# A change to a kernel

A Trainium2 kernel in Tile for eight cores. Each change is traced through the code before it is run; then its result is given, and at the end why.

## The inputs

From the reference program:

~~~python
D_MODEL = 1024
BATCH = 1
SEQ = 1024
DEPTH = 1
D_PLE = 256
RET_HEAD_DIM = 128
RET_WIDTH = D_MODEL // 2
RET_HEADS = RET_WIDTH // RET_HEAD_DIM
RET_CHUNK = 128
RWKV_HEAD_DIM = 64
RWKV_WIDTH = D_MODEL - RET_WIDTH
RWKV_HEADS = RWKV_WIDTH // RWKV_HEAD_DIM
DECAY_LORA = 64
AAA_LORA = 64
GATE_LORA = 128
D_FF = ((8 * D_MODEL + 3 * 256 - 1) // (3 * 256)) * 256
RET_COLS = 4 * RET_WIDTH
RWKV_COLS = 3 * RWKV_WIDTH + DECAY_LORA + AAA_LORA + GATE_LORA
IN_COLS = RET_COLS + RWKV_COLS
NORM_EPS = 1e-6
RET_GN_EPS = 1e-5
RWKV_GN_EPS = 64e-5
kernel_name = "hybrid_retention_rwkv7_parallel_heads"
_first_inputs = setup_float32
_narrow_inputs = setup_float32
~~~

The reference program's inputs, by name, type and shape, before any split over the cores:

~~~text
x: bfloat16 [1, 1024, 1024]
p: bfloat16 [1, 1, 1024, 256]
norm_mix_w: bfloat16 [1, 1024]
w_in: bfloat16 [1, 1024, 3840]
ret_norm_w: bfloat16 [1, 512]
rw_mu: bfloat16 [1, 1792]
rw_w0: bfloat16 [1, 512]
rw_w2: bfloat16 [1, 64, 512]
rw_a0: bfloat16 [1, 512]
rw_a2: bfloat16 [1, 64, 512]
rw_g2: bfloat16 [1, 128, 512]
rw_k_k: bfloat16 [1, 512]
rw_k_a: bfloat16 [1, 512]
rw_r_k: bfloat16 [1, 8, 64]
rw_ln_w: bfloat16 [1, 512]
rw_ln_b: bfloat16 [1, 512]
w_o: bfloat16 [1, 1024, 1024]
norm_ffn_w: bfloat16 [1, 1024]
w_gate: bfloat16 [1, 1024, 2816]
w_up: bfloat16 [1, 1024, 2816]
w_down: bfloat16 [1, 2816, 1024]
norm_ple_w: bfloat16 [1, 1024]
w_ple_gate: bfloat16 [1, 1024, 1024]
w_ple_up: bfloat16 [1, 256, 1024]
final_norm_w: bfloat16 [1024]
~~~

## The kernel

This version passes the check below. Parts that the changes do not touch are left out, as marked.

~~~python
from contextlib import ExitStack
import numpy as np
import ml_dtypes
import concourse.bass as bass
from concourse import mybir
from concourse.libnrt import PhysicalAddress
from concourse.replica_groups import get_dma_mask_from_physical, logical_to_physical_core_id
BF = mybir.dt.bfloat16
F32 = mybir.dt.float32
ALU = mybir.AluOpType
ACT = mybir.ActivationFunctionType
ALL8 = ("core_a", "core_b", "hbm")
# ... lines 13 to 28 left out
def _constants():
    bf = ml_dtypes.bfloat16
    i = np.arange(128)
    ident = np.eye(128, dtype=np.float32)
# ... lines 33 to 36 left out
    le = (i[:, None] <= i[None, :]).astype(np.float32)
# ... lines 38 to 60 left out
def kernel(tc, ins, outs):
    nc = tc.nc
    out = outs[0]
    V, S, G, PE, SP = nc.vector, nc.scalar, nc.gpsimd, nc.tensor, nc.sync
    pid = nc.partition_id()
# ... lines 66 to 70 left out
    def mm(o, l, r, start=True, stop=True, skip=False):
        return PE.matmul(o, lhsT=l, rhs=r, start=start, stop=stop, skip_group_check=skip)
    chain = []
    def wdma(o, i, window=2):
        ins_ = SP.dma_start(out=o, in_=i)
        if len(chain) >= window:
            tc.add_manual_dep(
                ins_.ins,
                chain[-window].ins.name,
                mybir.DependencyInfo(mybir.DependencyClass.Sync, mybir.DependencyReason.DATA),
                reason="prefetch window",
            )
        chain.append(ins_)
        return ins_
    wpool = tc.sbuf_pool(name="weights", bufs=1, side="right")
    pool = tc.sbuf_pool(name="keep", bufs=1)
    with wpool as wp, pool as kp, ExitStack() as wu_stack, tc.psum_pool(name="ps1", bufs=1) as pp:
# ... lines 88 to 92 left out
        vr = kp.tile([19, 128], BF, name="vr")
# ... lines 94 to 102 left out
        ident = pack[:, 0:128]
        rotm = pack[:, 128:256]
        lt = pack[:, 256:384]
        le = pack[:, 384:512]
# ... lines 107 to 115 left out
        with tc.sbuf_pool(name="p1", bufs=1) as p1, ExitStack() as pm_stack:
# ... lines 117 to 119 left out
            w3 = pm.tile([128, 8, 128], BF, name="w3")
# ... lines 121 to 123 left out
            wgate = p1.tile([128, 8, 512], BF, name="wgate")
# ... lines 125 to 132 left out
            lnb = p1.tile([128, 64], BF, name="lnb")
            rnw = p1.tile([128, 512], BF, name="rnw")
            win = ins["w_in"][0].rearrange("(k p) c -> p k c", p=128)
            manual = ExitStack()
            manual.enter_context(tc.manual_schedule(engines={mybir.EngineType.PE, mybir.EngineType.Activation, mybir.EngineType.DVE, mybir.EngineType.Pool}))
# ... lines 138 to 143 left out
            sq0 = pm.tile([128, 1024], BF, name="sq0", tag="e2", bufs=4)
# ... lines 145 to 148 left out
            def twice(n):
                return vr[n : n + 1, :].rearrange("o (h f) -> o h f", h=2)
            def dup(v):
                return v.unsqueeze(1).broadcast_to([1, 2, 64])
            SP.dma_start(out=w5[:], in_=win[:, :, 3584:3712])
            SP.dma_start(out=w4[:, :, 0:64], in_=win[:, :, bass.ds(2048 + pid * 64, 64)])
            SP.dma_start(out=w4[:, :, 64:128], in_=win[:, :, bass.ds(2560 + pid * 64, 64)])
            wdma(wgate[:, 0:6], win[:, 0:6, 1536:2048])
# ... lines 157 to 159 left out
            late(wa2[0:64, :], ins["rw_w2"][0])
            late(wa2[64:128, :], ins["rw_a2"][0])
            late(
                va[4:5, :].rearrange("o (h f) -> o h f", h=2),
                mu[0:1024].rearrange("(o s w) -> o s w", o=1, s=2)[:, :, bass.ds(pid * 64, 64)],
            )
            late(va[5:6, :].rearrange("o (h f) -> o h f", h=2), dup(ins["rw_k_k"][0:1, :]))
# ... lines 167 to 176 stand in the diff
            wdma(vr[11:19, :], ins["norm_ple_w"][0].rearrange("(k p) -> k p", p=128), 5)
            wdma(rnw[:], ins["ret_norm_w"][0:1, :].partition_broadcast(128), 6)
            wor = ins["w_o"][0].rearrange("(k p) f -> p k f", p=128)
            wdma(w5g[:], win[:, :, 3712:3840], 6)
            wdma(rmask[:], rmask_d[bass.ds(pid // 2, 1), :, :].rearrange("o p f -> (o p) f"), 6)
            wdma(rcol[:], rcol_d[bass.ds(pid // 2, 1), :, :].rearrange("o p f -> (o p) f"), 6)
            wdma(wo[:, 0:2], wor[:, 0:2], 6)
            wdma(lnw[:], ins["rw_ln_w"][0:1, :].partition_broadcast(128), 5)
            wdma(lnb[:], ins["rw_ln_b"][0:1, :].partition_broadcast(128), 5)
            wdma(wo[:, 2:4], wor[:, 2:4], 4)
            wdma(g2[:], ins["rw_g2"][0], 4)
            wdma(po[:], ins["p"][0, 0], 4)
            wdma(wpu[:], ins["w_ple_up"][0].rearrange("(k p) f -> p k f", p=128), 4)
            for k in range(4, 8, 2):
                wdma(wo[:, k : k + 2], wor[:, k : k + 2], 3)
            wgr = ins["w_gate"][0].rearrange("(k p) f -> p k f", p=128)
            wur = ins["w_up"][0].rearrange("(k p) f -> p k f", p=128)
            def wload(dst, src, kn=4, window=2, lo=0, hi=2816):
                for f0 in range(lo, hi, 512):
                    fn = min(512, 2816 - f0)
                    for k in range(0, 8, kn):
                        wdma(dst[:, k : k + kn, f0 : f0 + fn], src[:, k : k + kn, f0 : f0 + fn], window)
            wload(wg, wgr, 4, 3)
            wdma(fnw[:], ins["final_norm_w"].rearrange("(o d) -> o d", o=1).partition_broadcast(128))
            if True:
                def bank(n, b, dt=F32, w=512):
                    return pp.tile([128, w], dt, name=n, tag=f"b{b}", bufs=1)
                class Two:
                    def __init__(self, n, b):
                        self.t = [bank(f"{n}_{h}", b + h) for h in range(2)]
                    def __getitem__(self, idx):
                        p, f = idx
                        h = f.start // 512
                        return self.t[h][p, f.start - 512 * h : f.stop - 512 * h]
                ALLP = slice(0, 128)
                xnA = pm.tile([128, 9, 8, 128], BF, name="xnA")
                V.memset(xnA[:, 0, :, 127:128], 0.0)
                lrA = pm.tile([128, 9, 128], BF, name="lrA")
                V.memset(lrA[:, 0, 127:128], 0.0)
                V.tensor_scalar(st[:, 1:2], st[:, 0:1], 1.0 / 1024, 1e-6, op0=ALU.mult, op1=ALU.add)
                G.tensor_tensor(st[:, 2:3], st[:, 1:2], mhalf[:, 0:1], op=ALU.pow)
                xn = pm.tile([128, 1024], BF, name="xn", tag="e2", bufs=4)
                V.tensor_scalar(xn[:], xo[:], st[:, 2:3], None, op0=ALU.mult)
                pnm = bank("pnm", 1, BF, 40)
                PE.transpose(pnm[:, 0:8], nmr[:], ident[0:8, 0:8])
                V.tensor_copy(vecf[:, 16:24], pnm[:, 0:8])
                pt = bank("ptx", 0, BF, 1024)
                for k in range(8):
                    PE.transpose(pt[:, k * 128 : (k + 1) * 128], xn[:, k * 128 : (k + 1) * 128], ident)
                xnO = p1.tile([128, 8, 128], BF, name="xnO")
                lrO = p1.tile([128, 128], BF, name="lrO")
                plr = bank("plr", 2, F32, 128)
                for z in range(2):
                    K = slice(4 * z, 4 * z + 4)
                    V.tensor_tensor(
                        xnO[:, K],
                        pt[:, 512 * z : 512 * z + 512].rearrange("p (k t) -> p k t", k=4),
                        vecf[:, 16 + 4 * z : 20 + 4 * z].unsqueeze(2).broadcast_to([128, 4, 128]),
                        op=ALU.mult,
                    )
                    for k in range(4 * z, 4 * z + 4):
                        mm(plr[:], w5[:, k, 0:128], xnO[:, k, :], start=(k == 0), stop=(k == 7))
                V.tensor_copy(lrO[:], plr[:])
                with tc.collective(replica_groups=GROUPS, shared_outs=[xnA[:, 1:9], lrA[:, 1:9]], sems=3) as cc:
                    inc0 = cc.remote_dma_broadcast_einops(xnA[:, 1:9, 0:4], xnO[:, 0:4], remote_sem=cc.sems[0], repeat="R p k t -> S p R k t")
                    inc1 = cc.remote_dma_broadcast_einops(lrA[:, 1:9], lrO[:], remote_sem=cc.sems[1], repeat="R p t -> S p R t")
                    inc2 = cc.remote_dma_broadcast_einops(xnA[:, 1:9, 4:8], xnO[:, 4:8], remote_sem=cc.sems[2], repeat="R p k t -> S p R k t")
                    cc.wait_inc(cc.sems[0], inc0, acquire=[xnA[:, 1:9, 0:4]])
                    cc.wait_inc(cc.sems[1], inc1, acquire=[lrA[:, 1:9]])
# ... lines 246 to 252 stand in the diff
                PE.transpose(pva[:, 0:6], va[:], ident[0:6, 0:6])
                om = p1.tile([128, 10], F32, name="om")
                V.tensor_scalar(om[:, 1:3], pva[:, 0:2], -1.0, 1.0, op0=ALU.mult, op1=ALU.add)
                V.tensor_copy(vecf[:, 1:3], pva[:, 0:2])
                V.tensor_scalar(om[:, 4:6], pva[:, 2:4], 0.5, None, op0=ALU.mult)
                V.tensor_scalar(om[:, 0:1], pva[:, 4:5], -1.0, 1.0, op0=ALU.mult, op1=ALU.add)
                V.tensor_copy(vecf[:, 0:1], pva[:, 4:5])
                V.tensor_scalar(om[:, 6:7], pva[:, 5:6], -1.0, None, op0=ALU.mult)
                V.tensor_scalar(om[:, 9:10], pva[:, 5:6], 0.5, None, op0=ALU.mult)
                rkw = p1.tile([128, 2], BF, name="rkw")
                dg = [p1.tile([128, 128], BF, name=f"dg{i}") for i in range(2)]
                def columns():
                    V.tensor_copy(vecf[:, 3:4], pvr[:, 0:1])
                    V.tensor_copy(vecf[:, 7:9], pvr[:, 1:3])
                    V.tensor_scalar(om[:, 3:4], vecf[:, 3:4], -1.0, 1.0, op0=ALU.mult, op1=ALU.add)
                    V.tensor_scalar(om[:, 7:8], vecf[:, 7:8], 0.5, None, op0=ALU.mult)
                    V.tensor_scalar(om[:, 8:9], vecf[:, 7:8], -0.5, 1.0, op0=ALU.mult, op1=ALU.add)
                    V.tensor_scalar(rkw[:], half, vecf[:, 8:9], None, op0=ALU.mult)
                    V.memset(om[0:64, 3:4], 1.0)
                    V.memset(vecf[0:64, 3:4], 0.0)
                prevc = p1.tile([128, 8], BF, name="prevc")
                queue = []
                def fil(n):
                    for _ in range(min(n, len(queue))):
                        queue.pop(0)()
                def proj_one(dst, w, h, k):
                    mm(
                        dst[:].rearrange("p (r t) -> p r t", r=4),
                        w[:, k, 0:128],
                        xnA[:, 1 + 4 * h : 5 + 4 * h, k, :],
# ... lines 283 to 285 left out
                def proj(dst, w, h, ks=range(8)):
                    for k in ks:
                        proj_one(dst, w, h, k)
                def wt(n):
                    return p1.tile([128, 512], BF, name=n, tag="s_" + n, bufs=1)
                def c64(n, tag, bufs=2):
# ... lines 292 to 301 left out
                sq, at, am, bt, m_, kt, rt, rkk = (wt(n) for n in ("sq", "at", "am", "bt", "m_", "kt", "rt", "rkk"))
                XT12 = c64("XT12", "XT12", 1)
                k2 = m_
                ta, Gp, Gi, Gf = (s1(n) for n in ("ta", "Gp", "Gi", "Gf"))
                r_ = p1.tile([128, 512], BF, name="r_")
                k_ = p1.tile([128, 512], BF, name="k_")
                vtok = p1.tile([128, 8, 128], BF, name="vtok")
# ... lines 309 to 319 left out
                def q_proj(nm, w, b, k):
# ... lines 321 to 329 left out
                    if k == 7:
                        raw[nm] = pm.tile([128, 512], BF, name="raw" + nm)
                        S.copy(raw[nm][:], psqk[nm][:])
                def products(nm, E):
                    rc = pm.tile([128, 512], BF, name="rc" + nm)
                    rs2 = pm.tile([128, 512], BF, name="rs" + nm)
                    E.tensor_tensor(rc[:], raw[nm][:], trig[:, 0:512], op=ALU.mult)
                    E.tensor_tensor(rs2[:], raw[nm][:], trig[:, 512:1024], op=ALU.mult)
                    rot[nm] = (rc, rs2)
                mine = p1.tile([128, 2, 512], BF, name="mine")
                rr = p1.tile([128, 2, 2, 512], BF, name="rr")
                def rope(n, nm, sc, b):
                    rc, rs2 = rot[nm]
                    pr = bank("pr" + nm, b)
                    mm(pr[:], ident, rc[:], stop=False)
                    mm(pr[:], rotm, rs2[:], start=False)
                    S.activation(mine[:, n, :], pr[:], ACT.Copy, scale=sc)
                def chunk(n, c):
                    return rr[:, c // 4, n, (c % 4) * 128 : (c % 4) * 128 + 128]
                def swap_halves():
                    with tc.collective(replica_groups=GROUPS, shared_outs=[rr[:]], sems=1, alternate_barrier_sems=True) as cc:
                        for arm in tc.SwitchCoreId([mybir.EngineType.Pool]):
                            rank = arm.logical % 8
                            total = 0
                            for other in (rank ^ 1, rank):
                                phys = logical_to_physical_core_id(arm.logical - rank + other, arm.node_id_4)
                                pa = PhysicalAddress.from_phys(phys)
                                cc.remote_dma(
                                    rr[:, rank % 2],
                                    mine[:],
                                    remote_sem=cc.sems[0],
                                    pid=pa.pnc,
                                    routing_id=pa.rid,
                                    dma_engine_mask=get_dma_mask_from_physical(arm.pa.phys, phys),
                                )
                                total += bin(get_dma_mask_from_physical(phys, arm.pa.phys)).count("1")
                            cc.wait_inc(cc.sems[0], total, acquire=[rr[:]])
                def v_tok(g):
# ... lines 368 to 372 left out
                    S.copy(vtok[:, 4 * g : 4 * g + 4, :].rearrange("p c t -> p (c t)"), pv[:])
                def gd_gate():
                    psd = bank("psd", 7, F32, 132)
                    for k in range(8):
                        mm(psd[:, 1:129], w5g[:, k, :], xnO[:, k, :], start=(k == 0), stop=(k == 7))
                    for k in range(8):
                        mm(psd[:, 0:1], w5g[:, k, :], prevc[:, k : k + 1], start=(k == 0), stop=(k == 7))
                    S.activation(gd[:], psd[:, 1:129], ACT.Copy, scale=om[:, 2:3])
                    return psd
                def gd_finish(psd):
                    V.scalar_tensor_tensor(gd[:], psd[:, 0:128], vecf[:, 2:3], gd[:], op0=ALU.mult, op1=ALU.add)
# ... lines 384 to 395 stand in the diff
                            mm(psm[:, (c % 4) * 128 : (c % 4) * 128 + 128], lh[H, T], rh[H, T])
                        G4 = slice(4 * g, 4 * g + 4)
                        mb = mask.unsqueeze(1).broadcast_to([128, 4, 128])
                        if nm != "rk":
                            V.tensor_tensor(dst[:, G4], psm[:].rearrange("p (c t) -> p c t", c=4), mb, op=ALU.mult)
                        else:
                            S.copy(dst[:, G4].rearrange("p c t -> p (c t)"), psm[:])
                            G.tensor_tensor(dst[:, G4], dst[:, G4], mb, op=ALU.mult)
                def low_block(X21):
                    p21 = bank("p21", 5, BF)
                    for c in range(8):
                        PE.transpose(p21[0:64, c * 64 : c * 64 + 64], X21[P2, c, :], ident[P2, P2])
                    S.copy(XT12[0:64].rearrange("p c t -> p (c t)"), p21[0:64, :])
                def w_keys():
                    pta = bank("pta", 5, BF)
                    for j in range(4):
                        PE.transpose(pta[:, j * 128 : (j + 1) * 128], at[:, j * 128 : (j + 1) * 128], ident)
                    V.tensor_tensor(
                        Wa[:, :, 0:64].rearrange("p (g j) f -> p g j f", g=2),
                        pta[:].rearrange("p (j g f) -> p g j f", j=4, g=2),
                        n2[:].unsqueeze(3).broadcast_to([128, 2, 4, 64]),
                        op=ALU.mult,
                    )
                def w_values():
                    psq = bank("psq0", 5)
                    for c in range(8):
                        mm(psq[:, c * 64 : (c + 1) * 64], mats["ak"][:, c, :], vtok[:, c, 64:128])
# ... lines 423 to 425 left out
                def tokens(nm, src, b):
                    ptt = bank("pt" + nm, b, BF)
                    for j in range(4):
                        PE.transpose(ptt[:, j * 128 : (j + 1) * 128], src[:, j * 128 : (j + 1) * 128], ident)
                    tk = p1.tile([128, 4, 128], BF, name=nm)
                    S.copy(tk[:].rearrange("p j f -> p (j f)"), ptt[:])
                    mats[nm] = tk
# ... lines 433 to 435 left out
                def block_mm(dst, lh, rh, start=True):
                    for c in range(8):
                        for b in range(2):
                            B = slice(64 * b, 64 * b + 64)
                            mm(dst[B, c * 64 : c * 64 + 64], lh[B, c, :], rh[B, c, :], start=start, skip=not start)
# ... lines 441 to 443 left out
                def shift5(h):
                    C = slice(h * 512, (h + 1) * 512)
                    if h == 0:
                        V.tensor_scalar(t5[:, C], lrf[:, 128 + 512 * h : 640 + 512 * h], om[:, 1:2], None, op0=ALU.mult)
                    V.tensor_scalar(h5[:, C], lrf[:, 127 + 512 * h : 639 + 512 * h], vecf[:, 1:2], None, op0=ALU.mult)
                    V.tensor_tensor(h5[:, C], h5[:, C], t5[:, C], op=ALU.add)
                    S.activation(h5[0:64, C], h5[0:64, C], ACT.Tanh)
                def scale4(s, h):
                    P, H = slice(64 * s, 64 * s + 64), slice(64 * h, 64 * h + 64)
                    S.activation(t4[s][H, :], ps4[h][P, :], ACT.Copy, scale=om[P, 0:1])
                def shift4(s, h):
                    P, H = slice(64 * s, 64 * s + 64), slice(64 * h, 64 * h + 64)
# ... lines 456 to 458 left out
                    else:
                        V.scalar_tensor_tensor(hh[H, 0:1], ps4[0][P, 511:512], vecf[P, 0:1], t4[s][H, 0:1], op0=ALU.mult, op1=ALU.add)
                    V.scalar_tensor_tensor(hh[H, 1:512], ps4[h][P, 0:511], vecf[P, 0:1], t4[s][H, 1:512], op0=ALU.mult, op1=ALU.add)
# ... lines 462 to 464 left out
                    mm(psa[H, :], wa2[64:128, :], h5[64:128, h * 512 : (h + 1) * 512])
                S.activation(t5[:, 512:1024], lrf[:, 640:1152], ACT.Copy, scale=om[:, 1:2])
                shift5(0)
                shift5(1)
                psz = bank("psz", 4)
                psa = bank("psa", 5)
                for h in range(2):
# ... lines 472 to 488 stand in the diff
                gv = gcum[:].rearrange("p (j t) -> p j t", j=4)
                cmid = p1.tile([128, 5], F32, name="cmid")
                V.tensor_tensor_scan(gcum[:], thz[:], onesf[:].broadcast_to([128, 512]), 0.0, op0=ALU.add, op1=ALU.add)
                V.tensor_copy(cmid[:, 0:4].unsqueeze(2), gv[:, :, 63:64])
                V.tensor_tensor(gc[:].rearrange("p (j t) -> p j t", j=4), gv, cmid[:, 0:4].unsqueeze(2).broadcast_to([128, 4, 128]), op=ALU.subtract)
                scale4(1, 0)
                shift4(1, 0)
                scale4(1, 1)
                S.activation(Gi[:], gc[:], ACT.Exp, scale=LC)
                G.tensor_tensor(am[:], am[:], Gi[:], op=ALU.mult)
# ... lines 499 to 522 stand in the diff
                V.reciprocal(n2[:], n2[:])
                n2c = n2[:].rearrange("p h j -> p (h j)")
                n2b = n2c.unsqueeze(2).broadcast_to([128, 8, 64])
                V.tensor_tensor(M2[:], gtc.unsqueeze(1).broadcast_to([128, 8, 64]), n2b, op=ALU.mult)
                P2 = slice(64, 128)
                X = c64("x0", "X")
                psx = [bank(f"psx{g}", 4 + g) for g in range(2)]
                for g in range(2):
                    for c in range(4 * g, 4 * g + 4):
                        H, t0 = where(c)
                        for b in range(2):
                            T = slice(t0 + 64 * b, t0 + 64 * b + 64)
                            mm(psx[g][64 * b : 64 * b + 64, (c % 4) * 64 : (c % 4) * 64 + 64], at[H, T], bt[H, T])
# ... lines 536 to 538 left out
                for h in range(2):
                    S.copy(vraw[:, 2 + h * 512 : 514 + h * 512], ps3[h][:])
                fil(3)
                pxt = bank("pxt", 5, BF)
                for c in range(8):
                    for b in range(2):
                        B = slice(64 * b, 64 * b + 64)
                        PE.transpose(pxt[B, c * 64 : c * 64 + 64], X[B, c, :], ident[B, B])
                XT = c64("xt0", "XT")
                S.copy(flat(XT), pxt[:])
                shift4(0, 0)
                shift4(0, 1)
                TT = c64("tt0", "TT")
                V.tensor_tensor(TT[:], XT[:], idc.unsqueeze(1).broadcast_to([128, 8, 64]), op=ALU.add)
                V.tensor_scalar(dg[0][:], ident, om[:, 3:4], None, op0=ALU.mult)
                V.tensor_scalar(dg[1][:], ident, vecf[:, 3:4], None, op0=ALU.mult)
                fil(3)
                psX, psXT = bank("psX", 2), bank("psXT", 3)
                psT = bank("psT", 4)
                for lev in range(1, 6):
# ... lines 559 to 561 left out
                    if lev < 5:
                        block_mm(psXT, X, XT)
                        XTn = c64(f"xt{lev}", "XT")
                        S.copy(flat(XTn), psXT[:])
                        XT = XTn
                    if lev == 1:
                        mm(psT[:], ident, flat(TT), skip=True)
                    else:
                        block_mm(psT, X, TT, start=False)
                        TT = c64(f"tt{lev - 1}", "TT")
                        S.copy(flat(TT), psT[:])
                    X = Xn
# ... lines 574 to 594 stand in the diff
                    else:
                        fil(1)
                        w_values()
                block_mm(psT, X, TT, start=False)
                TT = c64("tt5", "TT")
                S.copy(flat(TT), psT[:])
                low_block(X21)
                fil(2)
                wu_box = []
                yra = p1.tile([128, 8, 64], BF, name="yra")
                yr = p1.tile([128, 8, 64], BF, name="yr", tag="s_Gi", bufs=1)
                rktok = p1.tile([128, 8, 128], BF, name="rktok")
                Rf = p1.tile([128, 8, 64], F32, name="Rf", tag="f", bufs=6)
                Rb = p1.tile([128, 8, 64], BF, name="Rb", tag="s_Gp", bufs=1)
                sm = p1.tile([128, 8, 128], BF, name="sm")
                def ret_tokens(b):
                    pk = bank("pk", b, BF, 1024)
                    for c in range(8):
                        PE.transpose(pk[:, c * 128 : (c + 1) * 128], chunk(0, c), ident)
                    S.activation(flat(rktok), pk[:], ACT.Copy, scale=rcol[:, 0:1])
                def ret_update():
                    psU = bank("psU", 4)
                    for c in range(7):
                        mm(psU[:, c * 64 : (c + 1) * 64], rktok[:, c, :], vtok[:, c, 0:64])
                    return psU
                def ret_state(c):
                    if c == 0:
                        V.tensor_copy(Rf[:, 1, :], psU[:, 0:64])
                    else:
                        V.scalar_tensor_tensor(Rf[:, c + 1, :], Rf[:, c, :], rcol[:, 2:3], psU[:, c * 64 : (c + 1) * 64], op0=ALU.mult, op1=ALU.add)
                def ret_scores(g):
                    pss[g] = bank(f"pss{g}", g)
                    for j in range(4):
                        mm(pss[g][:, j * 128 : (j + 1) * 128], chunk(0, 4 * g + j), chunk(1, 4 * g + j))
                def ret_mask(g):
                    G4 = slice(4 * g, 4 * g + 4)
                    mb = rmask[:].unsqueeze(1).broadcast_to([128, 4, 128])
                    if g == 0:
                        V.tensor_tensor(sm[:, G4], pss[g][:].rearrange("p (c t) -> p c t", c=4), mb, op=ALU.mult)
                    else:
                        S.copy(sm[:, G4].rearrange("p c t -> p (c t)"), pss[g][:])
                        G.tensor_tensor(sm[:, G4], sm[:, G4], mb, op=ALU.mult)
                pss = {}
                def ret_out():
                    psR = bank("psR", 6)
                    for c in range(8):
                        O = slice(c * 64, (c + 1) * 64)
                        mm(psR[:, O], sm[:, c, :], vtok[:, c, 0:64], stop=(c == 0))
                        if c > 0:
                            mm(psR[:, O], chunk(1, c), Rb[:, c, :], start=False)
                    S.activation(flat(yr), psR[:], ACT.Copy, scale=rcol[:, 1:2])
# ... lines 646 to 650 left out
                def rwkv_gate():
                    psg2 = bank("psg2", 4)
                    mm(psg2[:], gdb[:], g2[:])
                    S.copy(gsb[:], psg2[:])
                psu = {}
                def ple_in():
                    ptp = bank("ptp", 4, BF, 256)
                    for k in range(2):
                        PE.transpose(ptp[:, k * 128 : (k + 1) * 128], po[:, k * 128 : (k + 1) * 128], ident)
                    S.copy(pT[:], ptp[:])
# ... lines 661 to 665 left out
                def ple_out():
                    for h in range(2):
                        S.activation(up[:, h * 512 : h * 512 + 512], psu[h][:], ACT.Copy, scale=0.5)
                W = Wa
                R2 = p1.tile([128, 8, 128], BF, name="R2", tag="m_ak", bufs=1)
                L1, L2 = slice(0, 64), slice(64, 128)
                pw = Two("pw", 2)
                def split_copy(dst, src, P):
                    V.tensor_copy(dst[P, 0:4, :].rearrange("p c f -> p (c f)"), src[P, 0:512])
                    S.copy(dst[P, 4:8, :].rearrange("p c f -> p (c f)"), src[P, 512:1024])
# ... lines 676 to 703 stand in the diff
                V.tensor_copy(ph[0:64, 9:10], cmid[64:128, 0:1])
# ... lines 705 to 710 stand in the diff
                ysb = p1.tile([128, 8, 64], BF, name="ysb", tag="s_am", bufs=1)
                rs = p1.tile([128, 8], F32, name="rs")
                nb = p1.tile([128, 8], F32, name="nb")
                bv = p1.tile([128, 8, 64], BF, name="bv", tag="s_ta", bufs=1)
                sb = p1.tile([128, 2, 4], F32, name="sb")
                psM = bank("psM", 5)
                for c in range(8):
                    g, j = divmod(c, 4)
                    mm(psM[0:64, c * 64 : (c + 1) * 64], W[:, c, 0:64], btok[:, j, 64 * g : 64 * g + 64], stop=False)
                    mm(psM[0:64, c * 64 : (c + 1) * 64], sel0, sel0, start=False)
                V.tensor_copy(MT[:].rearrange("p c f -> p (c f)"), psM[0:64, :])
                psS = bank("psS", 2)
                psY = {}
                def ys(c):
                    return psY[c // 4][:, (c % 4) * 64 : (c % 4) * 64 + 64]
                for c in range(8):
                    g, j = divmod(c, 4)
# ... lines 728 to 741 stand in the diff
                    mm(psH.t[g][0:64, :], sel1 if g else sel0, rt[:], skip=True)
                    for c in range(4 * g, 4 * g + 4):
                        mm(psH[L1, c * 128 : (c + 1) * 128], W[:, c, 0:64], rbT[:, c, :], start=False, skip=True)
                    S.copy(HT[:, 4 * g : 4 * g + 4, :].rearrange("p j t -> p (j t)"), psH.t[g][0:64, :])
                def stats(c):
                    bs = p1.tile([128, 6], F32, name=f"bs{c}", tag="bs", bufs=4)
                    V.bn_stats(bs[:], ys(c))
                    V.bn_aggr(mv[:, c, :], bs[:])
                def scales(g):
                    Q = slice(4 * g, 4 * g + 4)
                    V.tensor_scalar(nb[:, Q], mv[:, Q, 1], 64e-5, None, op0=ALU.add)
                    G.tensor_tensor(rs[:, Q], nb[:, Q], mhalf[:, 0:4], op=ALU.pow)
                ymid = p1.tile([128, 4, 64], F32, name="ymid")
                def normalise_first():
                    Q = slice(0, 4)
                    V.scalar_tensor_tensor(nb[:, Q], mv[:, Q, 0], -1.0, rs[:, Q], op0=ALU.mult, op1=ALU.mult)
                    for c in range(4):
                        S.activation(ysb[:, c, :], ys(c), ACT.Identity, scale=rs[:, c : c + 1], bias=nb[:, c : c + 1])
                def affine_first():
                    V.tensor_tensor(ysb[:, 0:4], ysb[:, 0:4], lnw[:].unsqueeze(1).broadcast_to([128, 4, 64]), op=ALU.mult)
                    V.tensor_tensor(ysb[:, 0:4], ysb[:, 0:4], bv[:, 0:4], op=ALU.add)
                def centre(c):
                    V.scalar_tensor_tensor(ymid[:, c - 4, :], ys(c), mv[:, c, 0:1], lnw[:], op0=ALU.subtract, op1=ALU.mult)
                def rescale(c):
                    V.scalar_tensor_tensor(ysb[:, c, :], ymid[:, c - 4, :], rs[:, c : c + 1], bv[:, c, :], op0=ALU.mult, op1=ALU.add)
                states = {}
                def step(c):
                    O = slice(c * 64, (c + 1) * 64)
                    Sc = p1.tile([64, 64], BF, name=f"S{c}", tag="Sc", bufs=7)
                    V.tensor_scalar(Sc[:], psS[0:64, (c - 1) * 64 : c * 64], ph[0:64, c - 1 : c], None, op0=ALU.mult)
                    if c < 7:
                        mm(psS[0:64, O], MT[:, c, :], Sc[:], start=False, skip=True)
                    states[c] = Sc
                def y_own(c):
                    mm(ys(c), rbT[:, c, :], W[:, c, 64:128], start=(c % 4 == 0), skip=True)
                    mm(ys(c), rkT[:, c, :], vtok[:, c, 64:128], start=False, skip=True)
# ... lines 778 to 826 stand in the diff
                for c in range(4, 8):
                    stats(c)
                scales(1)
                normalise_first()
                psd = gd_gate()
                pvn = bank("pvn", 3, BF, 40)
                PE.transpose(pvn[:, 0:19], vr[:], ident[0:19, 0:19])
# ... lines 834 to 843 left out
                S.copy(vecf[:, 24:40], pvn[:, 3:19])
# ... lines 845 to 847 left out
                for f in range(8):
                    mm(pxs(f), xo[:, f * 128 : (f + 1) * 128], ident, start=(f % 4 == 0), skip=True)
                yw = p1.tile([128, 8, 64], BF, name="yw", tag="s_m_", bufs=1)
# ... lines 851 to 854 left out
                mr = p1.tile([128, 512], BF, name="mr", tag="s_kt", bufs=1)
                mvr = p1.tile([128, 4, 2], F32, name="mvr")
                for n in range(4):
                    bs = p1.tile([128, 6], F32, name=f"br{n}", tag="br", bufs=4)
# ... lines 859 to 861 left out
                V.tensor_scalar(rsr[:], mvr[:, :, 1], 1e-5, None, op0=ALU.add)
                G.tensor_tensor(rsr[:], rsr[:], mhalf[:, 0:4], op=ALU.pow)
                def w_out(ks, halves=(0, 1)):
# ... lines 865 to 885 left out
        with tc.sbuf_pool(name="p2", bufs=1, reuse_waits="tile") as p2:
# ... lines 887 to 924 left out
            for f0 in range(0, 22, 4):
# ... lines 926 to 932 left out
                rb = rF[:].unsqueeze(1).broadcast_to([128, nb, 128])
# ... lines 934 to 996 left out
            with tc.collective(replica_groups=GROUPS, shared_outs=[wo[:]], sems=4) as cc:
                for arm in tc.SwitchCoreId([mybir.EngineType.Pool]):
# ... lines 999 to 1001 left out
                    if rank:
                        mask = get_dma_mask_from_physical(arm.pa.phys, root)
                        for z, C in enumerate(pieces):
                            cc.remote_dma(wv[:, rank, C], yo[:, C], remote_sem=cc.sems[z], pid=rpa.pnc, routing_id=rpa.rid, dma_engine_mask=mask)
# ... lines 1006 to 1016 left out
~~~

## The check

Each version is built for the chip and then run in the instruction-level simulator with its race detector on. The run must end, and the outputs must be finite and agree with the reference within bounds. A version can fail by a data race, a semaphore race, a deadlock, NaN or inf, wrong values, a read of memory that it has not written, or a refusal by the build. The simulator fills memory that was never written with NaN and refuses most reads of bytes that still belong to an earlier tile. Tile gives a tile its slot at its first write; tiles of one tag take their slots in the order in which the code first writes them, while other ready work may be reordered; a deadlock over slots is found when the kernel is built.

## Change 1, to the kernel above

~~~diff
--- before.py
+++ after.py
@@ -167,10 +167,10 @@
             late(twice(0), dup(mu[bass.ds(1024 + pid * 64, 64)].rearrange("(o p) -> o p", o=1)))
             late(twice(1), dup(ins["rw_k_a"][0:1, :]))
             late(twice(2), dup(ins["rw_r_k"][0, 0:1, :]))
-            wdma(wgate[:, 6:8], win[:, 6:8, 1536:2048], 1)
             wdma(w3[:, :, 64:128], win[:, :, bass.ds(3072 + pid * 64, 64)], 1)
             wdma(w3[:, :, 0:64], win[:, :, bass.ds(1024 + pid * 64, 64)])
             wdma(wk[:], win[:, :, bass.ds(512 + (pid // 2) * 128, 128)])
+            wdma(wgate[:, 6:8], win[:, 6:8, 1536:2048])
             wdma(wq[:], win[:, :, bass.ds((pid // 2) * 128, 128)])
             wdma(trig[:], trig_d[bass.ds(pid % 2, 1), :, :].rearrange("o p f -> (o p) f"), 4)
             wdma(vr[3:11, :], ins["norm_ffn_w"][0].rearrange("(k p) -> k p", p=128), 4)
@@ -246,7 +246,7 @@
                     cc.wait_inc(cc.sems[2], inc2, acquire=[xnA[:, 1:9, 4:8]])
                 gw = p1.tile([128, 512], BF, name="gw")
                 gth = p1.tile([128, 512], BF, name="gth", tag="s_kn", bufs=1)
-                psg = bank("psg", 0)
+                psg = bank("psg", 1)
                 for k in range(6):
                     mm(psg[:], xnO[:, k, :], wgate[:, k, :], start=(k == 0), stop=False)
                 pva = bank("pva", 3, BF, 40)
@@ -384,12 +384,12 @@
                     S.activation(gd[:], gd[:], ACT.Tanh, scale=0.5)
                     V.tensor_scalar(gdb[:], gd[:], 0.5, 0.5, op0=ALU.mult, op1=ALU.add)
                 mats = {}
-                def masked(nm, lh, rh, mask, b, halves=(0, 1)):
+                def masked(nm, lh, rh, mask, b, halves=(0, 1), stride=1):
                     if nm not in mats:
                         mats[nm] = p1.tile([128, 8, 128], BF, name=nm + "T", tag="m_" + nm, bufs=1)
                     dst = mats[nm]
                     for g in halves:
-                        psm = bank(f"psm{nm}{g}", b + g)
+                        psm = bank(f"psm{nm}{g}", b + g * stride)
                         for c in range(4 * g, 4 * g + 4):
                             H, t0 = where(c)
                             T = slice(t0, t0 + 128)
@@ -472,17 +472,12 @@
                     proj(ps4[h], w4, h, range(4))
                 lora(0)
                 lora(1)
-                for k in range(6, 8):
-                    mm(psg[:], xnO[:, k, :], wgate[:, k, :], start=False, stop=(k == 7))
                 for h in range(2):
                     proj(ps4[h], w4, h, range(4, 8))
-                pvr = bank("pvr", 1, BF, 40)
-                PE.transpose(pvr[:, 0:3], vr[0:3, :], ident[0:3, 0:3])
                 thz = f32("thz")
                 S.activation(thz[:], psz[:], ACT.Tanh, scale=0.5, bias=om[:, 4:5])
                 S.activation(ta[:], psa[:], ACT.Tanh, scale=0.5, bias=om[:, 5:6])
                 S.activation(Gp[:], thz[:], ACT.Exp, scale=LC, bias=eps[:, 3:4])
-                S.activation(gth[:], psg[:], ACT.Tanh, scale=0.5)
                 G.tensor_scalar(Gp[:], Gp[:], om[:, 6:7], None, op0=ALU.mult)
                 G.tensor_scalar(am[:], ta[:], om[:, 9:10], om[:, 9:10], op0=ALU.mult, op1=ALU.add)
                 gcum, gc = f32("gcum"), f32("gc")
@@ -499,24 +494,25 @@
                 shift4(1, 1)
                 S.activation(Gf[:], gc[:], ACT.Exp, scale=-LC)
                 S.activation(sq[:], k_[:], ACT.Square, scale=om[:, 6:7])
-                S.copy(gw[:], psg[:])
                 V.tensor_tensor(Gp[:], Gp[:], Gf[:], op=ALU.mult)
                 V.tensor_tensor(at[:], k_[:], Gp[:], op=ALU.mult)
                 V.tensor_tensor(bt[:], k_[:], am[:], op=ALU.mult)
-                columns()
-                G.tensor_scalar(m_[:], ta[:], om[:, 7:8], om[:, 8:9], op0=ALU.mult, op1=ALU.add)
                 scale4(0, 0)
                 scale4(0, 1)
                 ps3 = [bank(f"ps3{h}", 6 + h) for h in range(2)]
-                for h in range(2):
-                    proj(ps3[h], w3, h)
+                proj(ps3[0], w3, 0)
+                pvr = bank("pvr", 0, BF, 40)
+                PE.transpose(pvr[:, 0:3], vr[0:3, :], ident[0:3, 0:3])
+                columns()
+                G.tensor_scalar(m_[:], ta[:], om[:, 7:8], om[:, 8:9], op0=ALU.mult, op1=ALU.add)
+                proj(ps3[1], w3, 1)
                 G.tensor_tensor(k2[:], k_[:], m_[:], op=ALU.mult)
                 G.tensor_tensor(kt[:], k2[:], Gi[:], op=ALU.mult)
                 G.tensor_copy(XT12[64:128], idc[64:128].unsqueeze(1).broadcast_to([64, 8, 64]))
                 k_items = [lambda k=k: q_proj("k", wk, 0, k) for h in range(1) for k in range(8)]
                 q_items = [lambda k=k: q_proj("q", wq, 1, k) for h in range(1) for k in range(8)]
                 queue += k_items + q_items
-                pn = bank("pn", 1, F32, 16)
+                pn = bank("pn", 0, F32, 16)
                 for j in range(4):
                     mm(pn[:, 2 * j : 2 * j + 2], sq[:, j * 128 : (j + 1) * 128], half)
                 V.tensor_scalar(n2[:], pn[:, 0:8].rearrange("p (j h) -> p h j", h=2), 1e-24, None, op0=ALU.max)
@@ -574,21 +570,25 @@
                     if lev == 1:
                         w_keys()
                         fil(2)
+                        for k in range(6, 8):
+                            mm(psg[:], xnO[:, k, :], wgate[:, k, :], start=False, stop=(k == 7))
                         products("k", G)
                         G.tensor_tensor(rt[:], r_[:], Gf[:], op=ALU.mult)
                         G.tensor_tensor(rkk[:], r_[:], k2[:], op=ALU.mult)
                     elif lev == 2:
                         masked("ak", kt, at, lt, 6, (0,))
+                        S.activation(gth[:], psg[:], ACT.Tanh, scale=0.5)
                     elif lev == 3:
                         masked("ak", kt, at, lt, 6, (1,))
                         v_tok(0)
                         X21 = c64("X21", "X21", 1)
-                        ps21 = [bank(f"ps21{g}", (1, 5)[g], F32, 256) for g in range(2)]
+                        ps21 = [bank(f"ps21{g}", (0, 5)[g], F32, 256) for g in range(2)]
                         for c in range(8):
                             H, t0 = where(c)
                             mm(ps21[c // 4][P2, (c % 4) * 64 : (c % 4) * 64 + 64], at[H, t0 + 64 : t0 + 128], bt[H, t0 : t0 + 64])
                     elif lev == 4:
                         v_tok(1)
+                        S.copy(gw[:], psg[:])
                         for g in range(2):
                             G4 = slice(4 * g, 4 * g + 4)
                             V.tensor_tensor(X21[P2, G4], ps21[g][P2, :].rearrange("p (c t) -> p c t", c=4), n2b[P2, G4], op=ALU.mult)
@@ -676,28 +676,6 @@
                 for c in range(8):
                     mm(pw[L1, c * 128 : (c + 1) * 128], TT[L1, c, :], W[L1, c, :])
                 split_copy(W, pw, L1)
-                masked("rb", bt, rt, le, 6, (0,))
-                fil(2)
-                pw2 = Two("pw2", 4)
-                for c in range(8):
-                    mm(pw2[L2, c * 128 : (c + 1) * 128], XT12[:, c, :], W[:, c, :])
-                split_copy(R2, pw2, L2)
-                masked("rb", bt, rt, le, 6, (1,))
-                rbT = mats["rb"]
-                fil(2)
-                tokens("bk", bt, 6)
-                for c in range(8):
-                    mm(pw[L2, c * 128 : (c + 1) * 128], TT[L2, c, :], R2[L2, c, :])
-                split_copy(W, pw, L2)
-                tokens("kk", kt, 7)
-                btok, ktok = mats["bk"], mats["kk"]
-                fil(8)
-                rope(0, "k", 128.0**-0.5, 0)
-                products("q", V)
-                G.tensor_scalar(gth[:], gth[:], 0.5, 0.5, op0=ALU.mult, op1=ALU.add)
-                G.tensor_tensor(gw[:], gw[:], gth[:], op=ALU.mult)
-                G.tensor_tensor(gw[:], gw[:], rnw[:], op=ALU.mult)
-                V.tensor_copy(prevc[:].unsqueeze(1), xnA[:, bass.ds(pid, 1), :, 127])
                 ph = p1.tile([64, 12], F32, name="ph")
                 V.tensor_tensor(ph[0:64, 0:3], cmid[0:64, 1:4], cmid[0:64, 0:3], op=ALU.subtract)
                 V.tensor_tensor(ph[0:64, 8:9], gcum[0:64, 511:512], cmid[0:64, 3:4], op=ALU.subtract)
@@ -705,6 +683,26 @@
                 V.tensor_tensor(ph[0:64, 3:4], ph[0:64, 8:9], ph[0:64, 9:10], op=ALU.add)
                 V.tensor_tensor(ph[0:64, 4:7], cmid[64:128, 1:4], cmid[64:128, 0:3], op=ALU.subtract)
                 S.activation(ph[0:64, 0:7], ph[0:64, 0:7], ACT.Exp, scale=-LC)
+                fil(1)
+                masked("rb", bt, rt, le, 6, (0,))
+                pw2 = Two("pw2", 4)
+                for c in range(8):
+                    mm(pw2[L2, c * 128 : (c + 1) * 128], XT12[:, c, :], W[:, c, :])
+                split_copy(R2, pw2, L2)
+                masked("rb", bt, rt, le, 6, (1,))
+                rbT = mats["rb"]
+                fil(1)
+                for c in range(8):
+                    mm(pw[L2, c * 128 : (c + 1) * 128], TT[L2, c, :], R2[L2, c, :])
+                tokens("bk", bt, 6)
+                split_copy(W, pw, L2)
+                tokens("kk", kt, 7)
+                btok, ktok = mats["bk"], mats["kk"]
+                fil(1)
+                G.tensor_scalar(gth[:], gth[:], 0.5, 0.5, op0=ALU.mult, op1=ALU.add)
+                G.tensor_tensor(gw[:], gw[:], gth[:], op=ALU.mult)
+                G.tensor_tensor(gw[:], gw[:], rnw[:], op=ALU.mult)
+                V.tensor_copy(prevc[:].unsqueeze(1), xnA[:, bass.ds(pid, 1), :, 127])
                 HT = p1.tile([64, 8, 128], BF, name="HT")
                 MT = p1.tile([64, 8, 64], BF, name="MT", tag="s_Gf", bufs=1)
                 mv = p1.tile([128, 8, 2], F32, name="mv")
@@ -728,14 +726,7 @@
                     O = slice(c * 64, (c + 1) * 64)
                     mm(psS[0:64, O], btok[:, j, 64 * g : 64 * g + 64], W[:, c, 64:128], start=(c == 0), skip=True)
                     mm(psS[0:64, O], ktok[:, j, 64 * g : 64 * g + 64], vtok[:, c, 64:128], start=False, skip=True)
-                rope(1, "q", 1.0, 1)
-                swap_halves()
-                pm_stack.close()
-                wup = wu_stack.enter_context(tc.sbuf_pool(name="wupool", bufs=1, side="right", reuse_waits="tile"))
-                wu = wup.tile([128, 8, 2816], BF, name="wu")
-                wload(wu, wur, 2, 3, 0, 1536)
-                wu_box.append(wu)
-                masked("rk", kt, rt, le, 0)
+                masked("rk", kt, rt, le, 0, (0, 1), 4)
                 rkT = mats["rk"]
                 psH = Two("psH", 6)
                 def h_out(g):
@@ -778,49 +769,59 @@
                 def y_state(c):
                     mm(ys(c), HT[:, c, :], states[c][:], start=False, skip=True)
                 step(1)
+                fil(2)
+                rope(0, "k", 128.0**-0.5, 0)
+                products("q", V)
+                step(2)
+                fil(8)
                 pn2 = bank("pn2", 4, F32, 16)
                 for j in range(4):
                     mm(pn2[:, 2 * j : 2 * j + 2], rkk[:, j * 128 : (j + 1) * 128], rkw[:])
-                step(2)
+                V.tensor_copy(sb[:], pn2[:, 0:8].rearrange("p (j h) -> p h j", h=2))
+                G.tensor_tensor(bv[:], vtok[:, :, 64:128], sb[:].rearrange("p h j -> p (h j)").unsqueeze(2).broadcast_to([128, 8, 64]), op=ALU.mult)
+                G.tensor_tensor(bv[:], bv[:], lnb[:].unsqueeze(1).broadcast_to([128, 8, 64]), op=ALU.add)
                 h_out(0)
-                V.tensor_copy(sb[:], pn2[:, 0:8].rearrange("p (j h) -> p h j", h=2))
                 step(3)
                 h_out(1)
-                ret_tokens(4)
-                ret_scores(0)
                 step(4)
-                ret_scores(1)
+                rope(1, "q", 1.0, 1)
                 psY[0], psY[1] = bank("psY0", 3), bank("psY1", 5)
-                ret_mask(0)
-                ret_mask(1)
-                G.tensor_tensor(bv[:], vtok[:, :, 64:128], sb[:].rearrange("p h j -> p (h j)").unsqueeze(2).broadcast_to([128, 8, 64]), op=ALU.mult)
-                G.tensor_tensor(bv[:], bv[:], lnb[:].unsqueeze(1).broadcast_to([128, 8, 64]), op=ALU.add)
+                swap_halves()
+                pm_stack.close()
+                wup = wu_stack.enter_context(tc.sbuf_pool(name="wupool", bufs=1, side="right", reuse_waits="tile"))
+                wu = wup.tile([128, 8, 2816], BF, name="wu")
+                wload(wu, wur, 2, 3, 0, 1536)
+                wu_box.append(wu)
                 for c in range(0, 4):
                     y_own(c)
-                psU = ret_update()
                 step(5)
                 for c in range(1, 4):
                     y_state(c)
                 for c in range(4, 8):
                     y_own(c)
-                ret_state(0)
                 stats(0)
-                ret_state(1)
                 stats(1)
-                ret_state(2)
                 step(6)
                 y_state(4)
                 y_state(5)
-                ret_state(3)
                 stats(2)
-                ret_state(4)
                 stats(3)
-                ret_state(5)
                 scales(0)
                 step(7)
-                ret_state(6)
                 y_state(6)
                 y_state(7)
+                for c in range(4, 8):
+                    stats(c)
+                scales(1)
+                normalise_first()
+                ret_tokens(4)
+                ret_scores(0)
+                ret_scores(1)
+                psU = ret_update()
+                ret_mask(0)
+                ret_mask(1)
+                for c in range(7):
+                    ret_state(c)
                 S.copy(Rb[:, 1:8, :], Rf[:, 1:8, :])
                 ret_out()
                 ret_exchange()
~~~

### Trace

1. Hunks in order.
 - 167: the `wgate[:, 6:8]` load moves after `wk`, and its window goes from 1 to 2.
 - 246: `psg` moves from bank 0 to bank 1.
 - 384: `masked` gains `stride`, default 1.
 - 472: the last two `psg` matmuls, `pvr` (bank 1) and the `gth` tanh leave.
 - 499: the `gw` copy leaves. `pvr` (bank 0), `columns()` and `m_` now sit between the two `proj(ps3[h])`. `pn` goes to bank 0.
 - 574: `psg` k=6,7 at lev 1, tanh at lev 2, `gw` copy at lev 4. `ps21[0]` goes to bank 0.
 - 676/705: `ph` comes earlier, the `fil` counts shrink, `tokens` move, and the ropes leave.
 - 728: ropes, swap and the `wu` load leave. `masked("rk")` takes banks 0 and 4.
 - 778: ropes, swap, `wu` and all retention work are placed later. `stats(4..7)`, `scales(1)` and `normalise_first()` are added.

2. Load order. `wdma` adds an edge to `chain[-window]`, always an earlier DMA. `wgate[:, 6:8]` now follows `w3[:, :, 0:64]`, and `wq` now follows `wk`. No edge points forward, so no cycle arises. The reader, `mm(psg[:], xnO[:, k, :], wgate[:, k, :], ...)` for k=6,7, still comes after the load in the code, and Tile orders it.

3. Bank 1 over the long `psg` group. `pnm` was there first and was read by `V.tensor_copy(vecf[:, 16:24], ...)`. `psg` k=0 starts; k=7 stops at lev 1; reads are the tanh at lev 2 and `S.copy(gw[:], psg[:])` at lev 4. Does anything else claim bank 1 in between? `pvr` and `pn` are now in bank 0, `ps21[0]` is in bank 0, and `q_proj("q", wq, 1, k)` is the next candidate. The Trainium skill's PSUM page says a second `first_mm` in the same bank and quadrant clears the open group's bits; here an intruder would be another tile of tag `b1` (`bufs=1`), which would have to wait for `psg`'s slot. The printed lines show none. The bank of `v_tok` (368 to 372) is left out, so nothing rests on it.

4. When does the first q item run? Queue: 8 k items, then 8 q items. The two `fil(3)` give 6 and lev 1 `fil(2)` gives 8, so k finishes and `raw["k"]` exists before `products("k", G)`. Levels 2, 3 and 4 show no `fil`; the lev 5 branch runs `fil(1)`, item 9, which is q k=0. The bank 1 slot then waits for the lev 4 `gw` copy, earlier on ScalarE and dependent only on `psg`. No cycle.

5. Do the q items finish before `products("q", V)`? Counts: 3+3+2+1 = 9; `fil(2)` after `low_block` 11; three `fil(1)` 14; `fil(2)` after `step(1)` 16. Item 16 is q k=7, which creates `raw["q"]`. `rope(0, "k")` and `products("q", V)` come next. The count is exact. Later `fil(8)` pops nothing because of `min(n, len(queue))`.

6. Bank 0 sequence: `ptx`, `pvr`, `pn`, k projection, `ps21[0]`, `psmrk0`, `prk`, `pss0`. `pvr` is read by `columns()`; `pn` by the VectorE max after `columns()`; the k projection by `S.copy(raw...)` at item 8; `ps21[0]` by VectorE at lev 4; `psmrk0` by ScalarE in `masked`; `prk` by the rope activation. Each reader precedes the next writer in code, and none needs that next writer. PE may pause at `pn` for `columns()`, which needs only the already issued `pvr` transpose. `pvr` is a bf16 transpose that clears the bits of bank 0 only; `pn` begins its columns with start=True.

7. Were values of `columns()` needed before its new place? It writes `vecf` 3, 7, 8, `om` 3, 7, 8 and `rkw`. Between old and new place stand `scale4(0, ·)`, using `om[:, 0:1]`, and `proj(ps3[0])`. `m_` moved with it, and `dg` and `rkw` are read later. Closed.

8. `psg` consumers: `gth` gets its tanh at lev 2 and `gw` its copy at lev 4; the GpSimd updates of both come after `tokens("kk", ...)`. All bytes are written first. GpSimd sees only SBUF. Another holder of tag `s_kn` is not printed.

9. `ph` block: it reads `cmid` and `gcum`, finished long before. The copy to `ph[0:64, 9:10]` stays before the add that reads it, and the Exp comes last. `step` reads `ph` later.

10. Triangular part: `tokens("bk", bt, 6)` now follows the `pw[L2]` matmuls. Bank 6 held `psmrb0`, read by VectorE in `masked`; bank 7 held `psmrb1`, likewise. `btok` and `ktok` are set before `psM` and `psS`. `R2` reuses tag `m_ak`, whose last reader is `w_values()` at lev 5.

11. `masked("rk", kt, rt, le, 0, (0, 1), 4)`: g=0 gives bank 0, g=1 gives 0+4 = 4. Bank 4 held `pw2`'s first half, drained by `split_copy(R2, pw2, L2)`. Bank 1 is avoided, where q is still accumulating (items 9 to 14 done). This closes the clash the old stride would have made. Bank 4 then holds `pn2`, `pk`, `psU`, in code order with readers `sb` copy, `rktok` activation and `ret_state`.

12. Banks 3, 5, 6, 7 and 2: `psY0` takes 3 after `pw`, `psY1` takes 5 after `psM`, `psH` takes 6 and 7 after the token copies, and `psS` keeps 2 alone. `h_out(0)` and `h_out(1)` precede every `y_state`.

13. The y accumulations: `y_own(0..3)` start bank 3 at c=0; `y_state(1..3)` follow `step(5)`. `y_own(4..7)` start bank 5 at c=4; `y_state(4),(5)` follow `step(6)`, and 6, 7 follow `step(7)`. `states[1..7]` are seven tiles on bufs=7. `stats(0..3)` come after `y_state(1..3)`, and the new `stats(4..7)` after `y_state(7)`. Nothing is read half summed.

14. Duplicate work: the untouched lines after `ret_exchange()` still run `stats(4..7)`, `scales(1)` and `normalise_first()`. Is the second run harmful? `stats` rereads `psY1` into `mv`, giving equal values. `scales(1)` rebuilds `nb[:, 4:8]` and `rs[:, 4:8]` from `mv`. `normalise_first` rebuilds `nb[:, 0:4]` from `mv` and `rs`, not from `nb`, and rewrites `ysb[:, 0:4]` from `psY0`. All are pure recomputation. Between them printed retention code uses banks 0, 1, 4 and 6 only, so banks 3 and 5 are intact. `affine_first` would break this if it ran between; no such call is in the hunk. Harmless.

15. Swap: `mine[:, 0]` is written by rope k and `mine[:, 1]` by rope q, both before `swap_halves()`. `cc.wait_inc(..., acquire=[rr[:]])` precedes `ret_tokens` and `ret_scores`, the first readers through `chunk`. Every core runs the same order, and `ret_exchange` still follows, so no collective order changes. GpSimd work now ahead of the swap (`rk` mask, `bv`) needs nothing from it.

16. `pm_stack.close()` still follows the last printed `pm` users: `xnA` in `prevc`, `wq` through item 16, `rc`/`rs2` in the ropes. `wu` opens after that, with tile-level waits; no tile grows.

17. Retention tail: `rktok` is written by `ret_tokens`, then `ret_update` reads it; `ret_state(0..6)` fills `Rf[:, 1..7]`, `S.copy(Rb[:, 1:8, :], ...)` matches. `ret_scores` in banks 0 and 1 follow the drained ropes. `ret_mask` precedes `ret_out`.

18. Forecast: no fault on the printed lines. The riskiest access is the q projection entering bank 1 after the lengthened `psg` group, closed by `S.copy(gw[:], psg[:])` at lev 4 before the lev 5 `fil(1)`; next is the exact count of 16 before `products("q", V)`. The remaining doubt is the unseen bank of `v_tok`. A pass is expected.

Verdict before the run: it passes the check (chance of passing: 84 in 100).

### Result

The version passed the check.

## Why change 1 passed

A near version deadlocked:

~~~text
concourse.bass_interp.DeadlockException: Deadlock detected!
Tile psmrk1_945 (needed by I-946, InstMatmult from kernel.py::72) is waiting for a slot of tag 'b1' of pool 'ps1' (bufs=1); all of that tag's slots are held by psq_768.
If the tiles on a line above must be live at the same time, raise bufs= for their tag or give some of them another tag.
Core 0, ins I-947, InstMatmult from kernel.py::72 deadlocked waiting for instruction I-946, InstMatmult from kernel.py::72 to start in instruction I-947
Core 0, ins I-948, InstMatmult from kernel.py::72 deadlocked waiting for instruction I-946, InstMatmult from kernel.py::72 to start in instruction I-948
[cut]
~~~

From that version to this one:

~~~diff
--- before.py
+++ after.py
@@ -385,10 +385,10 @@
                     V.tensor_scalar(gdb[:], gd[:], 0.5, 0.5, op0=ALU.mult, op1=ALU.add)
                 mats = {}
-                def masked(nm, lh, rh, mask, b, halves=(0, 1)):
+                def masked(nm, lh, rh, mask, b, halves=(0, 1), stride=1):
                     if nm not in mats:
                         mats[nm] = p1.tile([128, 8, 128], BF, name=nm + "T", tag="m_" + nm, bufs=1)
                     dst = mats[nm]
                     for g in halves:
-                        psm = bank(f"psm{nm}{g}", b + g)
+                        psm = bank(f"psm{nm}{g}", b + g * stride)
                         for c in range(4 * g, 4 * g + 4):
                             H, t0 = where(c)
@@ -727,5 +727,5 @@
                     mm(psS[0:64, O], btok[:, j, 64 * g : 64 * g + 64], W[:, c, 64:128], start=(c == 0), skip=True)
                     mm(psS[0:64, O], ktok[:, j, 64 * g : 64 * g + 64], vtok[:, c, 64:128], start=False, skip=True)
-                masked("rk", kt, rt, le, 0)
+                masked("rk", kt, rt, le, 0, (0, 1), 4)
                 rkT = mats["rk"]
                 psH = Two("psH", 6)
@@ -779,4 +779,6 @@
                     mm(pn2[:, 2 * j : 2 * j + 2], rkk[:, j * 128 : (j + 1) * 128], rkw[:])
                 V.tensor_copy(sb[:], pn2[:, 0:8].rearrange("p (j h) -> p h j", h=2))
+                G.tensor_tensor(bv[:], vtok[:, :, 64:128], sb[:].rearrange("p h j -> p (h j)").unsqueeze(2).broadcast_to([128, 8, 64]), op=ALU.mult)
+                G.tensor_tensor(bv[:], bv[:], lnb[:].unsqueeze(1).broadcast_to([128, 8, 64]), op=ALU.add)
                 h_out(0)
                 step(3)
@@ -791,6 +793,4 @@
                 wload(wu, wur, 2, 3, 0, 1536)
                 wu_box.append(wu)
-                G.tensor_tensor(bv[:], vtok[:, :, 64:128], sb[:].rearrange("p h j -> p (h j)").unsqueeze(2).broadcast_to([128, 8, 64]), op=ALU.mult)
-                G.tensor_tensor(bv[:], bv[:], lnb[:].unsqueeze(1).broadcast_to([128, 8, 64]), op=ALU.add)
                 for c in range(0, 4):
                     y_own(c)
~~~

The risky place is PSUM bank 1 across `masked("rk", ...)`. In this version the q projection is still open there. The queue holds 16 items. Before `masked("rk", ...)`, `fil` pops 3+3+2+1+2+1+1+1 = 14, so q k=5 is the last one issued. Items 15 and 16 come from the `fil(2)` after `step(1)`, and only then can `S.copy(raw[nm][:], psqk[nm][:])` read the tile and let its slot go.

The line that keeps this right is `masked("rk", kt, rt, le, 0, (0, 1), 4)`: with `b + g * stride` the halves take banks 0 and 4. Bank 4's earlier holder, `pw2`, was drained by `split_copy(R2, pw2, L2)`.

The near version has `b + g`, so half 1 asks for tag `b1`. Its message says `psmrk1_945` waits for `b1`, bufs=1, held by `psq_768`. The matmuls that would finish that tile stand later in PE's manual order, behind the waiting one, so the wait closes on itself. The one-slot rule comes from the code (`bufs=1`) and the message.

The near version also issues the `bv` operations later, after the `wu` load; the message does not involve them.

On a chip. No chip run of this version is shown, and a pass in the simulator leaves that open.

The trace in hindsight. The forecast was right. Step 11 decided it: it names bank 1 as the clash that the stride avoids. Its note "(items 9 to 14 done)" recounts correctly, as does step 5's 16.

Step 14 says "the untouched lines after `ret_exchange()` still run `stats(4..7)`"; in the diff the `for c in range(4, 8):` block, `scales(1)` and `normalise_first()` are added before `ret_tokens(4)`, while the kernel's own copy of them, printed right after line 826, lies below the last hunk and is not removed, so a second run is what the code shows and step 14 stands.

Steps 3 and 18 left `v_tok`'s bank open, since its lines are left out; the pass settles that it makes no deadlock or detected conflict here.

To carry over. When a projection is spread out as queue items, count the items popped before each later tile of its PSUM tag; with bufs=1 and a fixed PE order, a tile of that tag first written between the first item and the last deadlocks.
